# A change to a kernel

A Trainium2 kernel in Tile for eight cores. Each change is traced through the code before it is run; then its result is given, and at the end why.

## The inputs

From the reference program:

~~~python
D_MODEL = 1024
BATCH = 1
SEQ = 256
DEPTH = 1
HEAD_DIM = 64
MOBA_HEADS = 8
SB_HEADS = 8
MOBA_WIDTH = MOBA_HEADS * HEAD_DIM
SB_WIDTH = SB_HEADS * HEAD_DIM
MOBA_BLOCK = 256
MOBA_TOPK = 3
MOBA_Q_CHUNK = 16
SB_Q_BLOCK = 128
MEM_TOKENS = 256
X_HEADS = 4
X_HEAD_DIM = 128
X_WIDTH = X_HEADS * X_HEAD_DIM
D_FF = 4 * D_MODEL
IN_COLS = 3 * MOBA_WIDTH + 3 * SB_WIDTH + 2 * D_MODEL
RMS_EPS = 1e-6
NEG = -1e30
kernel_name = "hybrid_moba_stickbreak_gated_block"
_drawn_inputs = setup_float32
def setup_float32(seed: int = 0) -> dict:
    key = jax.random.key(0)
    ks = jax.random.split(key, 20)
    def w(k, shape, fan_in):
        return jax.random.normal(k, shape, jnp.float32) * (fan_in ** -0.5)
    def gain(k, shape):
        return 1.0 + 0.02 * jax.random.normal(k, shape, jnp.float32)
    L = DEPTH
    return {
        "x": jax.random.normal(ks[0], (BATCH, SEQ, D_MODEL), jnp.float32),
        "mem": jax.random.normal(ks[1], (BATCH, MEM_TOKENS, D_MODEL), jnp.float32),
        "g_mix": gain(ks[2], (L, D_MODEL)),
        "w_in": w(ks[3], (L, D_MODEL, IN_COLS), D_MODEL),
        "w_br_moba": w(ks[4], (L, MOBA_WIDTH, D_MODEL), MOBA_WIDTH),
        "w_br_sb": w(ks[5], (L, SB_WIDTH, D_MODEL), SB_WIDTH),
        "w_out": w(ks[6], (L, D_MODEL, D_MODEL), D_MODEL),
        "g_cross": gain(ks[7], (L, D_MODEL)),
        "g_mem": gain(ks[8], (L, D_MODEL)),
        "w_xq": w(ks[9], (L, D_MODEL, X_WIDTH), D_MODEL),
        "w_xkv": w(ks[10], (L, D_MODEL, 2 * X_WIDTH), D_MODEL),
        "w_xo": w(ks[11], (L, X_WIDTH, D_MODEL), X_WIDTH),
        "g_mlp": gain(ks[12], (L, D_MODEL)),
        "w_up": w(ks[13], (L, D_MODEL, D_FF), D_MODEL),
        "w_down": w(ks[14], (L, D_FF, D_MODEL), D_FF),
        "g_final": gain(ks[15], (D_MODEL,)),
    }
def setup_float32(seed=0):
    import zlib
    import numpy as np
    out = dict(_drawn_inputs(seed))
    spreads = {}
    factors = {'g_mix': 5.273, 'g_cross': 8.0, 'g_mem': 8.0, 'g_mlp': 9.989, 'g_final': 8.056}
    for name, (base, spread) in spreads.items():
        noise = np.random.default_rng([zlib.crc32(name.encode()), seed]).standard_normal(out[name].shape)
        drawn = base * np.exp(spread * noise) if base else spread * noise
        out[name] = __import__('jax').numpy.asarray(drawn.astype(out[name].dtype))
    for name, factor in factors.items():
        out[name] = (out[name] * factor).astype(out[name].dtype)
    return out
def setup_inputs():
    return {k: jnp.asarray(v).astype(jnp.bfloat16) for k, v in setup_float32(0).items()}
~~~

## The kernel

This version passes the check below.

~~~python
from concourse import mybir, bass
from concourse import masks
from concourse.libnrt import PhysicalAddress, get_dma_mask_from_physical, logical_to_physical_core_id
BF = mybir.dt.bfloat16
F16 = mybir.dt.float16
F32 = mybir.dt.float32
ACT = mybir.ActivationFunctionType
OP = mybir.AluOpType
AX = mybir.AxisListType
ALL8 = ("core_a", "core_b", "hbm")
GROUPS = [list(range(8))]
EPS = 1e-6
def input_shard_spec():
    return {
        "w_br_moba": (None, None, ALL8),
        "w_br_sb": (None, None, ALL8),
        "w_out": (None, ALL8, None),
        "w_xkv": (None, None, ALL8),
        "w_up": (None, None, ALL8),
        "w_down": (None, ALL8, None),
    }
def kernel(tc, ins, outs):
    nc = tc.nc
    out = outs[0]
    x_d, mem_d, w_in = ins["x"][0], ins["mem"][0], ins["w_in"][0]
    w_qkv = w_in[:, 0:3072].rearrange("(p k) (t j h c) -> p k t j h c", k=8, t=2, j=3, h=8)
    w_gate = w_in[:, 3072:5120].rearrange("(p k) (t s c) -> p k t s c", k=8, t=2, s=8)
    with tc.manual_schedule(), tc.sbuf_pool(name="sb", bufs=1) as sb, tc.psum_pool(name="ps", bufs=7) as psp, tc.psum_pool(name="pw", bufs=1) as pwp:
        def T(name, shape, dt):
            return sb.tile(shape, dt, name=name)
        def PS(name, shape, dt=F32):
            return psp.tile(shape, dt, name=name, tag="ps")
        e0 = T("e0", [128, 8, 256], F16)
        e1 = [T("e1a", [128, 8, 128], F16), T("e1b", [128, 8, 128], F16)]
        e2 = [T("e2a", [128, 8, 128], F16), T("e2b", [128, 8, 128], F16)]
        e4 = [T("e4a", [128, 8, 64], BF), T("e4b", [128, 8, 64], BF), T("e4c", [128, 8, 128], BF)]
        pieces = [(0, (0, 1, 2, 3)), (1, (0, 1, 2, 3)), (0, (4, 5, 6, 7)), (1, (4, 5, 6)), (1, (7,))]
        e5 = [T("e5" + "abcde"[n], [128, 8, 16 * len(cbs)], BF) for n, (h, cbs) in enumerate(pieces)]
        e6 = e0[:].bitcast(BF)
        shared = [t[:] for t in [e0] + e1 + e2 + e4 + e5]
        with tc.collective(replica_groups=GROUPS, shared_outs=shared, sems=15) as cc:
            sem = cc.sems
            def gather(i, dst, src):
                n = cc.remote_dma_broadcast_einops(dst[:], src, remote_sem=sem[i], repeat="R p f -> S p R f")
                cc.wait_inc(sem[i], n, acquire=[dst[:]])
            def alltoall(i, dst, src):
                n = cc.remote_dma_broadcast_einops(dst[:], src, remote_sem=sem[i], rearrange="R p S f -> S p R f")
                cc.wait_inc(sem[i], n, acquire=[dst[:]])
            def after(dma, inst):
                tc.add_manual_dep(dma.ins, inst.ins.name, mybir.DependencyInfo(mybir.DependencyClass.Sync, mybir.DependencyReason.DATA))
            x_t = T("x_t", [128, 2, 1024], BF)
            xv = x_d.rearrange("(t p) d -> p t d", p=128)
            pid_s = nc.sync.partition_id()
            nc.scalar.dma_start(out=x_t[:, 0], in_=xv[:, 0])
            nc.scalar.dma_start(out=x_t[:, 1], in_=xv[:, 1])
            gmix = T("gmix", [128, 8], BF)
            nc.scalar.dma_start(out=gmix[:], in_=ins["g_mix"][0].rearrange("(p k) -> p k", k=8))
            nc.scalar.preload_act_table_set("natural_log_exp_and_others")
            wqk = [None, None]
            for t in (1, 0):
                wqk[t] = T("wqk%d" % t, [128, 8, 2, 64], BF)
                for j in range(2):
                    nc.sync.dma_start(out=wqk[t][:, :, j], in_=w_qkv[:, :, t, j, bass.ds(pid_s, 1), :].rearrange("p k a c -> p k (a c)"))
            wv = T("wv", [128, 8, 2, 64], BF)
            for t in (1, 0):
                nc.sync.dma_start(out=wv[:, :, t], in_=w_qkv[:, :, t, 2, bass.ds(pid_s, 1), :].rearrange("p k a c -> p k (a c)"))
            wg = T("wg", [128, 8, 2, 128], BF)
            for t in range(2):
                nc.sync.dma_start(out=wg[:, :, t], in_=w_gate[:, :, t, bass.ds(pid_s, 1), :].rearrange("p k a c -> p k (a c)"))
            mem_t = T("mem_t", [128, 2, 1024], BF)
            nc.sync.dma_start(out=mem_t[:, 0], in_=mem_d[0:128, :])
            nc.sync.dma_start(out=mem_t[:, 1], in_=mem_d[128:256, :])
            wbr = T("wbr", [128, 8, 128], BF)
            nc.sync.dma_start(out=wbr[0:64], in_=ins["w_br_moba"][0].rearrange("(s d) c -> d s c", d=64))
            nc.sync.dma_start(out=wbr[64:128], in_=ins["w_br_sb"][0].rearrange("(s d) c -> d s c", d=64))
            gmem = T("gmem", [128, 8], BF)
            nc.sync.dma_start(out=gmem[:], in_=ins["g_mem"][0].rearrange("(p k) -> p k", k=8))
            glr = T("glr", [24, 128], BF)
            nc.sync.dma_start(out=glr[0:8], in_=ins["g_cross"][0].rearrange("(k p) -> k p", p=128))
            nc.sync.dma_start(out=glr[8:16], in_=ins["g_mlp"][0].rearrange("(k p) -> k p", p=128))
            nc.sync.dma_start(out=glr[16:24], in_=ins["g_final"][0:1024].rearrange("(k p) -> k p", p=128))
            wo = T("wo", [128, 1024], BF)
            nc.sync.dma_start(out=wo[:, 0:256], in_=ins["w_out"][0][:, 0:256])
            nones = T("nones", [128, 128], BF)
            nc.vector.memset(nones[:], -1.0)
            wz = T("wz", [128, 512], BF)
            nc.vector.memset(wz[:], 0.0)
            idb = T("idb", [128, 128], BF)
            masks.make_identity(nc, idb[:])
            id2 = T("id2", [128, 2, 256], BF)
            nc.vector.memset(id2[:], 0.0)
            ones_m = T("ones_m", [128, 128], BF)
            nc.vector.memset(ones_m[:], 1.0 / 1024)
            ones_h = T("ones_h", [128, 128], F16)
            nc.vector.memset(ones_h[:], 1.0)
            one = T("one", [1, 1], F32)
            nc.vector.memset(one[:], 1.0)
            epst = T("epst", [128, 1], F32)
            nc.vector.memset(epst[:], EPS)
            ngm = T("ngm", [128, 128], BF)
            nc.vector.memset(ngm[:], 0.0)
            slopes = T("slopes", [128, 8], F32)
            for h in range(8):
                nc.vector.memset(slopes[:, h:h + 1], 2.0 ** (-(h + 1)))
            nsuf = T("nsuf", [128, 128], BF)
            nc.gpsimd.affine_select(out=nsuf[:], in_=nones[:], pattern=[[-1, 128]], compare_op=OP.is_ge, fill=0.0, base=0, channel_multiplier=1)
            nc.gpsimd.affine_select(out=ngm[:], in_=ngm[:], pattern=[[1, 128]], compare_op=OP.is_gt, fill=-1e30, base=0, channel_multiplier=-1)
            ali = T("ali", [128, 384], F32)
            nc.gpsimd.iota(ali[:, 0:128], pattern=[[1, 128]], base=0, channel_multiplier=-1, allow_small_or_imprecise_dtypes=True)
            nc.gpsimd.iota(ali[:, 128:384], pattern=[[1, 256]], base=-128, channel_multiplier=-1, allow_small_or_imprecise_dtypes=True)
            nc.gpsimd.affine_select(out=ali[:, 0:128], in_=ali[:, 0:128], pattern=[[-1, 128]], compare_op=OP.is_ge, fill=-1e32, base=0, channel_multiplier=1)
            nc.gpsimd.affine_select(out=ali[:, 128:384], in_=ali[:, 128:384], pattern=[[-1, 256]], compare_op=OP.is_ge, fill=-1e32, base=128, channel_multiplier=1)
            pid_p = nc.gpsimd.partition_id()
            gmem_f = T("gmem_f", [128, 8], F32)
            slope = T("slope", [128, 1], F32)
            nc.gpsimd.tensor_copy(slope[:], slopes[:, bass.ds(pid_p, 1)])
            ali_b = T("ali_b", [128, 384], BF)
            nc.gpsimd.tensor_scalar(ali_b[:], ali[:], slope[:], None, op0=OP.mult)
            sel = T("sel", [128, 2, 32], BF)
            nc.gpsimd.tensor_copy(id2[:, 0, 0:128], idb[:])
            nc.gpsimd.tensor_copy(id2[:, 1, 128:256], idb[:])
            nc.gpsimd.tensor_copy(sel[:], id2[:, :, bass.ds(pid_p * 32, 32)])
            warm = pwp.tile([128, 512], F32, name="warm", tag="pw")
            def keep_warm(n):
                for _ in range(n):
                    nc.tensor.matmul(warm[:], nones[:], wz[:], start=True, stop=True)
            keep_warm(5)
            idf = T("idf", [128, 128], F32)
            nc.vector.tensor_copy(idf[:], idb[:])
            idh = T("idh", [128, 128], F16)
            nc.vector.tensor_copy(idh[:], idb[:])
            gmix_f = T("gmix_f", [128, 8], F32)
            junk = T("junk", [128, 1024], F32)
            xss = T("xss", [128, 2], F32)
            rstd = T("rstd", [128, 2], F32)
            junk2 = T("junk2", [128, 1024], BF)
            nc.vector.scalar_tensor_tensor(junk2[:], x_t[:, 0], 1.0 / 1024, x_t[:, 0], OP.mult, OP.mult, accum_out=xss[:, 0:1])
            nc.vector.tensor_copy(gmix_f[:], gmix[:])
            nc.scalar.activation(junk[:], x_t[:, 1], ACT.Square, scale=1.0 / 32, accum_out=xss[:, 1:2])
            xg = T("xg", [128, 8, 256], F16)
            pts = [PS("pt", [128, 2, 256], BF) for _ in range(4)]
            for t in range(2):
                for k in range(8):
                    nc.tensor.transpose(pts[k // 2][:, k % 2, t * 128:t * 128 + 128], x_t[:, t, k::8], idb[:])
            def evac_x(k):
                if k >= 6:
                    nc.scalar.activation(xg[:, k], pts[k // 2][:, k % 2], ACT.Copy, scale=gmix_f[:, k:k + 1])
                else:
                    nc.vector.tensor_scalar(xg[:, k], pts[k // 2][:, k % 2], gmix_f[:, k:k + 1], None, op0=OP.mult)
            nc.scalar.activation(rstd[:], xss[:], ACT.Ln, bias=epst[:])
            nc.scalar.activation(rstd[:], rstd[:], ACT.Exp, scale=-0.5)
            for k in (0, 1, 2, 3, 6, 7):
                evac_x(k)
            for k in (4, 5):
                evac_x(k)
            keep_warm(1)
            zps = PS("zps", [128, 384])
            nc.tensor.matmul(zps[:, 0:128], idb[:], ngm[:], start=True, stop=True)
            nc.tensor.matmul(zps[:, 256:384], idb[:], ngm[:], start=False, stop=True, skip_group_check=True)
            rps = PS("rps", [128, 256])
            qkp = {}
            def qk_mm(t, ks, first):
                for k in ks:
                    nc.tensor.matmul(qkp[t][:], wqk[t][:, k].rearrange("p j c -> p (j c)"), xg[:, k], start=(first and k == ks[0]), stop=(k == 5))
            qkp[1] = PS("qkp", [128, 256])
            qk_mm(1, (0, 1, 2), True)
            for t in range(2):
                nc.tensor.matmul(rps[:, t * 128:t * 128 + 128], rstd[:, t:t + 1].to_broadcast([128, 128]), idf[:], start=True, stop=True)
            qk_mm(1, (3, 6, 7, 4, 5), False)
            rbc = T("rbc", [128, 256], F32)
            nc.scalar.copy(rbc[:], rps[:])
            qTs = [T("qTa", [128, 256], F32), T("qTb", [128, 256], F16)]
            kTs = [T("kTa", [128, 256], F32), T("kTb", [128, 256], F16)]
            for t in (1, 0):
                if t == 0:
                    qkp[t] = PS("qkp", [128, 256])
                    qk_mm(0, (0, 1, 2, 3, 6, 7, 4, 5), True)
                r0 = 64 * t
                nc.vector.scalar_tensor_tensor(qTs[t][r0:r0 + 64], qkp[t][0:64], 0.125, rbc[0:64], OP.mult, OP.mult)
                nc.vector.tensor_tensor(kTs[t][r0:r0 + 64], qkp[t][64:128], rbc[64:128], op=OP.mult)
            sps = [PS("sps", [128, 128]), PS("sps", [128, 256])]
            nc.tensor.matmul(sps[1][:], idb[:], ali_b[:, 128:384], start=True, stop=True)
            nc.tensor.matmul(sps[0][:], idb[:], ali_b[:, 0:128], start=True, stop=True)
            nc.tensor.matmul(zps[:, 0:256], kTs[1][64:128, 0:128], qTs[1][64:128, :], start=False, stop=True, skip_group_check=True)
            nc.tensor.matmul(zps[:, 256:384], kTs[1][64:128, 128:256], qTs[1][64:128, 128:256], start=False, stop=True, skip_group_check=True)
            vps = [PS("vps", [128, 128]) for _ in range(2)]
            def v_mm(t):
                for k in range(8):
                    nc.tensor.matmul(vps[t][:], xg[:, k, t * 128:t * 128 + 128], wv[:, k].rearrange("p t c -> p (t c)"), start=(k == 0), stop=(k == 7))
            v_mm(0)
            nc.tensor.matmul(sps[1][:], qTs[0][0:64, 128:256], kTs[0][0:64, :], start=False, stop=True, skip_group_check=True)
            nc.tensor.matmul(sps[0][:], qTs[0][0:64, 0:128], kTs[0][0:64, 0:128], start=False, stop=True, skip_group_check=True)
            az = T("az", [128, 384], F32)
            l_t = T("l_t", [128, 384], F16)
            r_hi = T("r_hi", [128, 384], BF)
            r_lo = T("r_lo", [128, 384], BF)
            nmx = T("nmx", [128, 2], F32)
            prc = T("prc", [128, 2], F32)
            psum_ = T("psum_", [128, 2], F32)
            p_t = T("p_t", [128, 384], F16)
            a_t = T("a_t", [128, 384], F16)
            v_t = T("v_t", [128, 2, 128], F16)
            tsl = (slice(0, 128), slice(128, 384))
            def suffix(lh, lo, rh):
                nc.tensor.matmul(zps[:, 0:384], lh[:], rh[:], start=False, stop=True, skip_group_check=True)
                nc.tensor.matmul(zps[:, 128:256], lo[:], rh[:, 256:384], start=False, stop=True, skip_group_check=True)
            def gate_mm(t, ks):
                for k in ks:
                    nc.tensor.matmul(gps[t][:], wg[:, k, t], xg[:, k], start=(k == 0), stop=(k == 7))
            r_f = T("r_f", [128, 384], F32)
            nc.scalar.activation(az[:], zps[:], ACT.Abs)
            nc.vector.tensor_scalar(r_f[:], zps[:], 0.0, None, op0=OP.max)
            nc.scalar.activation(az[:], az[:], ACT.Exp, scale=-1.0)
            nc.scalar.activation(l_t[:], az[:], ACT.Ln, bias=1.0)
            nc.vector.tensor_copy(r_hi[:], r_f[:])
            for t in (1, 0):
                nc.vector.tensor_reduce(nmx[:, t:t + 1], sps[t][:], axis=AX.X, op=OP.max, negate=True)
            nc.vector.tensor_tensor(r_lo[:], r_f[:], r_hi[:], op=OP.subtract)
            gps = [PS("gps", [128, 256]), PS("gps", [128, 256])]
            v_mm(1)
            suffix(nsuf, nones, r_hi)
            suffix(nsuf, nones, l_t)
            suffix(nsuf, nones, r_lo)
            nc.scalar.activation(v_t[:, 0], vps[0][:], ACT.Copy, scale=rstd[:, 0:1])
            for t in (1, 0):
                nc.scalar.activation(p_t[:, tsl[t]], sps[t][:], ACT.Exp, bias=nmx[:, t:t + 1], accum_out=psum_[:, t:t + 1])
                nc.vector.reciprocal(prc[:, t:t + 1], psum_[:, t:t + 1])
                nc.vector.tensor_scalar(p_t[:, tsl[t]], p_t[:, tsl[t]], prc[:, t:t + 1], None, op0=OP.mult)
            nc.scalar.activation(v_t[:, 1], vps[1][:], ACT.Copy, scale=rstd[:, 1:2])
            nc.scalar.activation(a_t[:], zps[:], ACT.Exp)
            mss = T("mss", [128, 3], F32)
            nc.scalar.activation(junk[:], mem_t[:, 0], ACT.Square, accum_out=mss[:, 0:1])
            nc.scalar.preload_act_table_set("sigmoid_and_others")
            ptp = [PS("ptp", [128, 128], F16), PS("ptp", [128, 256], F16)]
            pT = T("pT", [128, 384], F16)
            for i in range(2):
                nc.tensor.transpose(ptp[1][:, 128 * i:128 * i + 128], p_t[:, 128 + 128 * i:256 + 128 * i], idh[:])
            nc.vector.tensor_copy(pT[:, 128:384], ptp[1][:])
            gate_mm(0, range(0, 4))
            nc.tensor.transpose(ptp[0][:], p_t[:, 0:128], idh[:])
            nc.vector.tensor_copy(pT[:, 0:128], ptp[0][:])
            gate_mm(0, range(4, 6))
            gt = T("gt", [128, 2, 256], F32)
            def gate_act(t):
                nc.vector.tensor_tensor(gt[:, t], gps[t][:], rbc[:], op=OP.mult)
                nc.scalar.activation(gt[:, t], gt[:, t], ACT.Sigmoid)
            ops = [PS("ops", [128, 128]) for _ in range(2)]
            o_t = [T("o_ta", [128, 128], F16), T("o_tb", [128, 128], F16)]
            for h in range(2):
                for r0, src in ((64, a_t), (0, pT)):
                    nc.tensor.matmul(ops[h][r0:r0 + 64, :], v_t[:, 0, r0:r0 + 64], src[:, 128 * h:128 * h + 128], start=True, stop=(h == 0), tile_position=(0, r0))
                    if h == 1:
                        nc.tensor.matmul(ops[h][r0:r0 + 64, :], v_t[:, 1, r0:r0 + 64], src[:, 256:384], start=False, stop=True, tile_position=(0, r0))
                i_o = nc.vector.tensor_copy(o_t[h][:], ops[h][:])
                gather(1 + h, e1[h], o_t[h][:])
            nc.gpsimd.tensor_copy(gmem_f[:], gmem[:])
            after(nc.sync.dma_start(out=wo[:, 256:1024], in_=ins["w_out"][0][:, 256:1024]), i_o)
            wxkv = T("wxkv", [128, 8, 128], BF)
            nc.sync.dma_start(out=wxkv[:], in_=ins["w_xkv"][0].rearrange("(p k) c -> p k c", k=8))
            wxq = T("wxq", [128, 8, 512], BF)
            wxq_d = ins["w_xq"][0].rearrange("(k p) c -> p k c", p=128)
            for ks in (slice(0, 2), slice(2, 4), slice(4, 6)):
                nc.sync.dma_start(out=wxq[:, ks], in_=wxq_d[:, ks])
            mrs = T("mrs", [128, 2], F32)
            mg = T("mg", [128, 8, 256], F16)
            mps = [None] * 4
            gate_mm(0, range(6, 8))
            def mem_sq(h):
                hs = slice(512 * h, 512 * h + 512)
                nc.vector.scalar_tensor_tensor(junk2[:, hs], mem_t[:, 1, hs], 1.0, mem_t[:, 1, hs], OP.mult, OP.mult, accum_out=mss[:, 1 + h:2 + h])
            gate_act(0)
            mem_sq(0)
            gate_mm(1, range(8))
            def mem_tr(i):
                if i == 0:
                    mps[i] = pwp.tile([128, 2, 256], BF, name="mps_w", tag="pw")
                else:
                    mps[i] = PS("mps", [128, 2, 256], BF)
                for k in range(2):
                    for u in range(2):
                        nc.tensor.transpose(mps[i][:, k, u * 128:u * 128 + 128], mem_t[:, u, 2 * i + k::8], idb[:])
            mem_tr(0)
            glp = PS("glp", [128, 24], BF)
            nc.tensor.transpose(glp[:], glr[:], idb[0:24, 0:24])
            gl = T("gl", [128, 24], BF)
            def evac_mem(k, eng):
                if eng is nc.vector:
                    nc.vector.tensor_scalar(mg[:, k], mps[k // 2][:, k % 2], gmem_f[:, k:k + 1], None, op0=OP.mult)
                else:
                    nc.scalar.activation(mg[:, k], mps[k // 2][:, k % 2], ACT.Copy, scale=gmem_f[:, k:k + 1])
            gate_act(1)
            nc.scalar.preload_act_table_set("natural_log_exp_and_others")
            nc.vector.tensor_copy(gl[:], glp[:])
            mem_sq(1)
            nc.vector.tensor_tensor(mss[:, 1:2], mss[:, 1:2], mss[:, 2:3], op=OP.add)
            nc.scalar.activation(mrs[:], mss[:, 0:2], ACT.Ln, scale=1.0 / 1024, bias=epst[:])
            nc.scalar.activation(mrs[:], mrs[:], ACT.Exp, scale=-0.5)
            mrs_h = T("mrs_h", [128, 2], F16)
            mrs_l = T("mrs_l", [128, 2], F16)
            m0 = T("m0", [128, 256], F16)
            m1 = T("m1", [128, 256], F16)
            m_t = T("m_t", [128, 256], F16)
            for h in range(2):
                yps = [PS("yps", [128, 128]) for t in range(2)]
                for s in range(8):
                    for t in range(2):
                        nc.tensor.matmul(yps[t][:], wbr[64 * t:64 * t + 64, s], e1[h][64 * t:64 * t + 64, s], start=(s == 0), stop=(s == 7), tile_position=(64 * t, 0))
                ts = slice(128 * h, 128 * h + 128)
                nc.vector.tensor_tensor(m0[:, ts], yps[0][:], gt[:, 0, ts], op=OP.mult)
                nc.vector.tensor_tensor(m1[:, ts], yps[1][:], gt[:, 1, ts], op=OP.mult)
                nc.vector.tensor_tensor(m_t[:, ts], m0[:, ts], m1[:, ts], op=OP.add)
            mem_tr(1)
            nc.vector.tensor_copy(mrs_h[:], mrs[:])
            nc.vector.tensor_tensor(mrs_l[:], mrs[:], mrs_h[:], op=OP.subtract)
            evac_mem(0, nc.vector)
            xp = [T("xpa", [128, 8, 4, 32], F16), T("xpb", [128, 8, 4, 32], F16)]
            wps = {}
            for h in range(2):
                for j in range(2):
                    wps[h, j] = PS("wp_", [128, 4, 128])
                    for c in range(4):
                        cb = 4 * j + c
                        nc.tensor.matmul(wps[h, j][:, c], wo[:, 128 * cb:128 * cb + 128], m_t[:, 128 * h:128 * h + 128], start=True, stop=True)
            def evac_w(copy, h, j):
                return copy(xp[j][:, 4 * h:4 * h + 4].rearrange("p s c t -> p c s t"), wps[h, j][:].rearrange("p c (s t) -> p c s t", s=4))
            for h in range(2):
                evac_w(nc.scalar.copy, h, 0)
                i_xp = evac_w(nc.vector.tensor_copy, h, 1)
            for j in range(2):
                alltoall(3 + j, e2[j], xp[j][:].rearrange("p s c t -> p s (c t)"))
            mem_tr(2)
            mem_tr(3)
            for k in (3, 2, 4, 5):
                evac_mem(k, nc.scalar)
            for k in (1, 6, 7):
                evac_mem(k, nc.vector)
            kvps = PS("kvps", [128, 256])
            def kv_mm(ks):
                for k in ks:
                    nc.tensor.matmul(kvps[:], wxkv[:, k], mg[:, k], start=(k == 0), stop=(k == 5))
            mrp = PS("mrp", [128, 256])
            for u in range(2):
                for v, m in enumerate((mrs_h, mrs_l)):
                    nc.tensor.matmul(mrp[:, u * 128:u * 128 + 128], m[:, u:u + 1].to_broadcast([128, 128]), idh[:], start=(v == 0), stop=(v == 1))
            mrbc = T("mrbc", [128, 256], F32)
            nc.scalar.copy(mrbc[:], mrp[:])
            after(nc.sync.dma_start(out=wxq[:, 6:8], in_=wxq_d[:, 6:8]), i_xp)
            xt = [PS("xta", [128, 4, 32]), PS("xtb", [128, 4, 32])]
            x1g = T("x1g", [128, 8, 32], F16)
            sq = T("sq", [128, 8, 32], BF)
            for h in range(2):
                for c in range(4):
                    cb = 4 * h + c
                    for u in range(2):
                        nc.tensor.matmul(xt[h][:, c], x_t[:, u, 128 * cb:128 * cb + 128], sel[:, u], start=(c == 0 and u == 0), stop=True, skip_group_check=True)
            kv_mm((0, 3, 1, 2, 4, 6, 7, 5))
            kv_t = T("kv_t", [128, 256], F16)
            def x1_half(h):
                for r in range(8):
                    nc.tensor.matmul(xt[h][:].rearrange("p c t -> p (c t)"), idh[:], e2[h][:, r], start=False, stop=True, skip_group_check=True)
                hs = slice(4 * h, 4 * h + 4)
                if h == 1:
                    nc.scalar.activation(sq[:, hs], xt[h][:], ACT.Square)
                nc.vector.tensor_tensor(x1g[:, hs], xt[h][:], gl[:, hs].unsqueeze(2).to_broadcast([128, 4, 32]), op=OP.mult)
                if h == 0:
                    nc.scalar.activation(sq[:, hs], xt[h][:], ACT.Square)
            i_kv = nc.vector.tensor_tensor(kv_t[:], kvps[:], mrbc[:], op=OP.mult)
            gather(0, e0, kv_t[:])
            x1_half(0)
            x1_half(1)
            wxo = T("wxo", [128, 4, 1024], BF)
            wxo_d = ins["w_xo"][0].rearrange("(k p) c -> p k c", p=128)
            for i in range(4):
                d = nc.sync.dma_start(out=wxo[:, :, 256 * i:256 * i + 256], in_=wxo_d[:, :, 256 * i:256 * i + 256])
                if i == 0:
                    after(d, i_kv)
            wup = T("wup", [128, 8, 512], BF)
            wup_d = ins["w_up"][0].rearrange("(k p) c -> p k c", p=128)
            for ks in (slice(0, 2), slice(4, 5)):
                nc.sync.dma_start(out=wup[:, ks], in_=wup_d[:, ks])
            q2p = PS("q2p", [128, 4, 32])
            def q2_mm(ks):
                for k in ks:
                    for h in range(4):
                        nc.tensor.matmul(q2p[:, h], wxq[:, k, 128 * h:128 * h + 128], x1g[:, k], start=(k == 0 and h == 0), stop=(k == 7), skip_group_check=True)
            ssp = PS("ssp", [128, 32])
            def ss_mm(ks):
                for k in ks:
                    nc.tensor.matmul(ssp[:], ones_m[:], sq[:, k], start=(k == 0), stop=(k == 7))
            q2_mm(range(0, 4))
            ss_mm(range(8))
            q2_mm(range(4, 8))
            r1 = T("r1", [128, 32], F32)
            q2T = T("q2T", [128, 4, 32], F16)
            nc.scalar.activation(r1[:], ssp[:], ACT.Ln, bias=epst[:])
            nc.scalar.activation(r1[:], r1[:], ACT.Exp, scale=-0.5)
            nc.vector.scalar_tensor_tensor(q2T[:], q2p[:], 128 ** -0.5, r1[:].unsqueeze(1).to_broadcast([128, 4, 32]), OP.mult, OP.mult)
            s2p = PS("s2p", [128, 256])
            for h in range(4):
                nc.tensor.matmul(s2p[32 * h:32 * h + 32, :], q2T[:, h], e0[:, h], start=True, stop=True, tile_position=(0, 32 * h))
            vx = T("vx", [128, 4, 2, 128], F16)
            vtp = [PS("vtp", [128, 2, 2, 128], F16) for _ in range(2)]
            for h in range(4):
                for m in range(2):
                    nc.tensor.transpose(vtp[h // 2][:, h % 2, m], e0[:, 4 + h, 128 * m:128 * m + 128], idh[:])
            nm2 = T("nm2", [128, 1], F32)
            nc.vector.tensor_reduce(nm2[:], s2p[:], axis=AX.X, op=OP.max, negate=True)
            nc.vector.tensor_copy(vx[:, 0:2], vtp[0][:])
            p2 = T("p2", [128, 256], F16)
            l2 = T("l2", [128, 1], F32)
            nc.scalar.activation(p2[:], s2p[:], ACT.Exp, bias=nm2[:], accum_out=l2[:])
            nc.scalar.copy(vx[:, 2:4], vtp[1][:])
            nc.vector.reciprocal(l2[:], l2[:])
            p2tp = PS("p2tp", [128, 2, 128], F16)
            for m in range(2):
                nc.tensor.transpose(p2tp[:, m], p2[:, 128 * m:128 * m + 128], idh[:])
            dl = T("dl", [128, 128], F16)
            nc.vector.tensor_scalar(dl[:], idh[:], l2[:], None, op0=OP.mult)
            lbp = PS("lbp", [128, 128])
            nc.tensor.matmul(lbp[:], ones_h[:], dl[:], start=True, stop=True)
            p2T = T("p2T", [128, 2, 128], F16)
            nc.vector.tensor_copy(p2T[:], p2tp[:])
            o2p = PS("o2p", [128, 4, 32])
            for h in range(4):
                for m in range(2):
                    nc.tensor.matmul(o2p[:, h], vx[:, h, m], p2T[:, m, 32 * h:32 * h + 32], start=(m == 0), stop=(m == 1))
            lb = T("lb", [128, 4, 32], F32)
            nc.scalar.copy(lb[:], lbp[:].rearrange("p (h t) -> p h t", h=4))
            o2T = T("o2T", [128, 4, 32], F16)
            nc.vector.tensor_tensor(o2T[:], o2p[:], lb[:], op=OP.mult)
            warm = pwp.tile([128, 512], F32, name="warm2", tag="pw")
            keep_warm(2)
            hblocks = [(0, 1), (4, 5), (2, 3, 6, 7)]
            h3 = [T("h3" + "abc"[n], [128, len(cbs), 32], BF) for n, cbs in enumerate(hblocks)]
            sq2 = T("sq2", [128, 8, 2, 2, 16], BF)
            i_h3 = []
            def x2_blocks(n, o, c0):
                j = c0 // 4
                for cb in (c0, c0 + 1):
                    for h in range(4):
                        nc.tensor.matmul(xt[j][:, cb % 4], wxo[:, h, 128 * cb:128 * cb + 128], o2T[:, h], start=False, stop=True, skip_group_check=True)
                i_h3.append(nc.vector.tensor_tensor(h3[n][:, o:o + 2], xt[j][:, c0 % 4:c0 % 4 + 2], gl[:, 8 + c0:10 + c0].unsqueeze(2).to_broadcast([128, 2, 32]), op=OP.mult))
            for n, cbs in enumerate(hblocks):
                for o in range(0, len(cbs), 2):
                    x2_blocks(n, o, cbs[o])
                gather((5, 6, 12)[n], e4[n], h3[n][:].rearrange("p c t -> p (c t)"))
            for j in range(2):
                nc.scalar.activation(sq2[:, 4 * j:4 * j + 4].rearrange("p c h i t -> p (c h) i t"), xt[j][:].rearrange("p c (h t) -> p (c h) t", h=2).unsqueeze(2).to_broadcast([128, 8, 2, 16]), ACT.Square)
            for k in (5, 2, 3, 6, 7):
                d = nc.sync.dma_start(out=wup[:, k], in_=wup_d[:, k])
                if k in (5, 6):
                    after(d, i_h3[0 if k == 5 else 3])
            wdn = T("wdn", [128, 4, 1024], BF)
            wdn_d = ins["w_down"][0].rearrange("(k p) c -> p k c", p=128)
            for i in range(4):
                fs, cs = slice(2 * (i % 2), 2 * (i % 2) + 2), slice(512 * (i // 2), 512 * (i // 2) + 512)
                nc.sync.dma_start(out=wdn[:, fs, cs], in_=wdn_d[:, fs, cs])
            keep_warm(1)
            ups = [PS("ups", [128, 256]) for _ in range(4)]
            u2 = T("u2", [128, 4, 256], BF)
            u_r = T("u_r", [128, 4, 256], BF)
            def up_mm(n):
                cbs = hblocks[n]
                e4v = e4[n][:].rearrange("p r (c t) -> p c r t", c=len(cbs))
                order = [(i, f) for i in range(min(2, len(cbs))) for f in range(4)] + [(i, f) for f in range(4) for i in range(2, len(cbs))]
                for i, f in order:
                        k = cbs[i]
                        nc.tensor.matmul(ups[f][:], wup[:, k, 128 * f:128 * f + 128], e4v[:, i], start=(k == 0), stop=(k == 7))
            up_mm(0)
            ss2p = PS("ss2p", [128, 32])
            for k in range(8):
                nc.tensor.matmul(ss2p[:].rearrange("p (h t) -> p h t", h=2), ones_m[:], sq2[:, k, :, 0], start=(k == 0), stop=(k == 7))
            d2 = T("d2", [128, 32], F32)
            nc.vector.tensor_scalar(d2[:], ss2p[:], EPS, None, op0=OP.add)
            x2d = T("x2d", [128, 8, 32], F32)
            x2d_h = T("x2d_h", [128, 8, 32], BF)
            x2d_l = T("x2d_l", [128, 8, 32], BF)
            for j in range(2):
                nc.vector.tensor_tensor(x2d[:, 4 * j:4 * j + 4], xt[j][:], d2[:].unsqueeze(1).to_broadcast([128, 4, 32]), op=OP.mult)
            ez = T("ez", [128, 32], F32)
            nc.vector.scalar_tensor_tensor(ez[:], d2[:], EPS, d2[:], OP.mult, OP.mult)
            ezr = T("ezr", [1, 2, 8, 16], F32)
            nc.vector.tensor_copy(ezr[:], ez[0:1].rearrange("p (h t) -> p h t", h=2).unsqueeze(2).to_broadcast([1, 2, 8, 16]))
            nc.gpsimd.tensor_copy(x2d_h[:], x2d[:])
            nc.gpsimd.tensor_tensor(x2d_l[:], x2d[:], x2d_h[:], op=OP.subtract)
            def rows_ms(dst, sq_, cbs):
                for cb in cbs:
                    for g in range(4):
                        nc.tensor.matmul(dst[32 * g:32 * g + 32], sq_(cb).rearrange("p i t -> p (i t)"), ones_m[:, 0:1], start=False, stop=(cb == 7), tile_position=(0, 32 * g), skip_group_check=True)
            up_mm(1)
            up_mm(2)
            for f in range(4):
                nc.scalar.activation(u_r[:, f], ups[f][:], ACT.Relu)
                nc.vector.tensor_tensor(u2[:, f], u_r[:, f], u_r[:, f], op=OP.mult)
            u2v = u2[:].rearrange("p f (s h t) -> p f h s t", s=8, h=2)
            p5 = [T("p5" + "abcde"[n], [128, 8, len(cbs), 16], BF) for n, (h, cbs) in enumerate(pieces)]
            for n, (h, cbs) in enumerate(pieces):
                tiles = [cbs[i:i + 2] for i in range(0, len(cbs), 2)]
                dps = [PS("dps", [128, len(bs), 128]) for bs in tiles]
                for fs in (((0,), (1,), (2,), (3,)) if n == 0 else ((0, 1), (2, 3)) if n < 3 else ((0, 1, 2, 3),)):
                    for dp, bs in zip(dps, tiles):
                        for i, cb in enumerate(bs):
                            for f in fs:
                                nc.tensor.matmul(dp[:, i].rearrange("p (s t) -> p s t", s=8), wdn[:, f, 128 * cb:128 * cb + 128], u2v[:, f, h], start=(f == 0 and i == 0), stop=(f == 3), skip_group_check=True)
                for m, (dp, bs) in enumerate(zip(dps, tiles)):
                    dst = p5[n][:, :, 2 * m:2 * m + len(bs)].rearrange("p s b t -> p b s t")
                    (nc.vector.tensor_copy if m else nc.scalar.copy)(dst, dp[:].rearrange("p b (s t) -> p b s t", s=8))
                alltoall((7, 8, 9, 13, 14)[n], e5[n], p5[n][:].rearrange("p s b t -> p s (b t)"))
            zp = [[PS("zp", [128, 4, 16]) for q in range(2)] for h in range(2)]
            def preload(h):
                for q in range(2):
                    for v, part in enumerate((x2d_h, x2d_l)):
                        nc.tensor.matmul(zp[h][q][:], idb[:], part[:, 4 * q:4 * q + 4, 16 * h:16 * h + 16], start=(v == 0), stop=True, skip_group_check=True)
            sq3 = [T("sq3" + "ab"[h], [128, 8, 2, 16], BF) for h in range(2)]
            zg = [T("zg" + "ab"[h], [128, 8, 2, 16], BF) for h in range(2)]
            fin = [T("fin" + "ab"[h], [128, 256], BF) for h in range(2)]
            r3 = [T("r3" + "ab"[h], [128, 1], F32) for h in range(2)]
            r3p, zr = {}, {}
            def zsum(n):
                h, cbs = pieces[n]
                q, o = cbs[0] // 4, cbs[0] % 4
                for r in range(8):
                    nc.tensor.matmul(zp[h][q][:, o:o + len(cbs)].rearrange("p c t -> p (c t)"), idb[:], e5[n][:, r], start=False, stop=True, skip_group_check=True)
            def square_gain(h, q):
                qs = slice(4 * q, 4 * q + 4)
                zv = zp[h][q][:].unsqueeze(2).to_broadcast([128, 4, 2, 16])
                nc.scalar.activation(sq3[h][:, qs], zv, ACT.Square)
                nc.vector.tensor_tensor(zg[h][:, qs], zv, gl[:, 16 + 4 * q:20 + 4 * q].unsqueeze(2).unsqueeze(3).to_broadcast([128, 4, 2, 16]), op=OP.mult)
            def sums(h, q):
                if q == 0:
                    r3p[h] = PS("r3p", [128, 1])
                    nc.tensor.matmul(r3p[h][:], ezr[:, h].rearrange("p c t -> p (c t)"), one[:], start=True, stop=True, skip_group_check=True)
                rows_ms(r3p[h], lambda cb: sq3[h][:, cb], range(4 * q, 4 * q + 4))
            def to_rows(h):
                zr[h] = [PS("zr", [128, 128]) for _ in range(2)]
                for cb in range(8):
                    g, j = cb // 2, cb % 2
                    nc.tensor.matmul(zr[h][j][32 * g:32 * g + 32], zg[h][:, cb].rearrange("p i t -> p (i t)"), idb[:], start=True, stop=True, tile_position=(0, 32 * g), skip_group_check=True)
            def norm(h):
                nc.scalar.activation(r3[h][:], r3p[h][:], ACT.Ln)
                nc.scalar.activation(r3[h][:], r3[h][:], ACT.Exp, scale=-0.5)
            def finish(h):
                nc.vector.tensor_scalar(fin[h][:, 0:128], zr[h][0][:], r3[h][:], None, op0=OP.mult)
                nc.scalar.activation(fin[h][:, 128:256], zr[h][1][:], ACT.Copy, scale=r3[h][:])
            preload(0)
            zsum(0)
            square_gain(0, 0)
            preload(1)
            zsum(2)
            square_gain(0, 1)
            zsum(1)
            square_gain(1, 0)
            sums(0, 0)
            zsum(3)
            sums(0, 1)
            norm(0)
            zsum(4)
            square_gain(1, 1)
            to_rows(0)
            finish(0)
            sums(1, 0)
            sums(1, 1)
            norm(1)
            to_rows(1)
            finish(1)
            for arm in tc.SwitchCoreId([mybir.EngineType.Pool]):
                rank = arm.logical % 8
                masks_ = []
                for r in range(8):
                    src = logical_to_physical_core_id(arm.logical - rank + r, arm.node_id_4)
                    dst = logical_to_physical_core_id(arm.logical - rank, arm.node_id_4)
                    masks_.append(get_dma_mask_from_physical(src, dst))
                to = PhysicalAddress.from_phys(dst, node_id=arm.node_id_4)
                n_in = sum(bin(m).count("1") for m in masks_)
                for h in range(2):
                    for g in range(4):
                        cc.remote_dma(e6[32 * g + 16 * h:32 * g + 16 * h + 16, rank], fin[h][32 * g:32 * g + 16], remote_sem=sem[10 + h], pid=to.pnc, routing_id=to.rid, dma_engine_mask=masks_[rank])
                if rank == 0:
                    for h in range(2):
                        cc.wait_inc(sem[10 + h], 4 * n_in, acquire=[e0[32 * g + 16 * h:32 * g + 16 * h + 16] for g in range(4)])
            ov = out[0].rearrange("(r h t) (g j) -> h g t r j", h=2, t=16, g=4)
            for h in range(2):
                for g in range(4):
                    (nc.scalar if g % 2 else nc.sync).dma_start(out=ov[h, g], in_=e6[32 * g + 16 * h:32 * g + 16 * h + 16])
~~~

## The check

Each version is built for the chip and then run in the instruction-level simulator with its race detector on. The run must end, and the outputs must be finite and agree with the reference within bounds. A version can fail by a data race, a semaphore race, a deadlock, NaN or inf, wrong values, a read of memory that it has not written, or a refusal by the build. The simulator fills memory that was never written with NaN and refuses most reads of bytes that still belong to an earlier tile. Tile gives a tile its slot at its first write; tiles of one tag take their slots in the order in which the code first writes them, while other ready work may be reordered; a deadlock over slots is found when the kernel is built.

## Change 1, to the kernel above

~~~diff
--- before.py
+++ after.py
@@ -36,8 +36,8 @@
         e4 = [T("e4a", [128, 8, 64], BF), T("e4b", [128, 8, 64], BF), T("e4c", [128, 8, 128], BF)]
         pieces = [(0, (0, 1, 2, 3)), (1, (0, 1, 2, 3)), (0, (4, 5, 6, 7)), (1, (4, 5, 6)), (1, (7,))]
         e5 = [T("e5" + "abcde"[n], [128, 8, 16 * len(cbs)], BF) for n, (h, cbs) in enumerate(pieces)]
-        e6 = e0[:].bitcast(BF)
-        shared = [t[:] for t in [e0] + e1 + e2 + e4 + e5]
+        e6 = T("e6", [32, 8, 1024], BF)
+        shared = [t[:] for t in [e0] + e1 + e2 + e4 + e5 + [e6]]
         with tc.collective(replica_groups=GROUPS, shared_outs=shared, sems=15) as cc:
             sem = cc.sems
             def gather(i, dst, src):
@@ -119,7 +119,8 @@
             sel = T("sel", [128, 2, 32], BF)
             nc.gpsimd.tensor_copy(id2[:, 0, 0:128], idb[:])
             nc.gpsimd.tensor_copy(id2[:, 1, 128:256], idb[:])
-            nc.gpsimd.tensor_copy(sel[:], id2[:, :, bass.ds(pid_p * 32, 32)])
+            nc.gpsimd.tensor_copy(sel[:], id2[:].rearrange("p u (k e) -> p u k e", e=8)[:, :, :, bass.ds(pid_p, 1)].rearrange("p u k e -> p u (k e)"))
+            nc.gpsimd.memset(e6[:].rearrange("p r j -> p (r j)").bitcast(F32), 0.0)
             warm = pwp.tile([128, 512], F32, name="warm", tag="pw")
             def keep_warm(n):
                 for _ in range(n):
@@ -322,7 +323,7 @@
                         cb = 4 * j + c
                         nc.tensor.matmul(wps[h, j][:, c], wo[:, 128 * cb:128 * cb + 128], m_t[:, 128 * h:128 * h + 128], start=True, stop=True)
             def evac_w(copy, h, j):
-                return copy(xp[j][:, 4 * h:4 * h + 4].rearrange("p s c t -> p c s t"), wps[h, j][:].rearrange("p c (s t) -> p c s t", s=4))
+                return copy(xp[j][:, :, :, 16 * h:16 * h + 16].rearrange("p s c t -> p c s t"), wps[h, j][:].rearrange("p c (t s) -> p c s t", s=8))
             for h in range(2):
                 evac_w(nc.scalar.copy, h, 0)
                 i_xp = evac_w(nc.vector.tensor_copy, h, 1)
@@ -574,11 +575,10 @@
                 n_in = sum(bin(m).count("1") for m in masks_)
                 for h in range(2):
                     for g in range(4):
-                        cc.remote_dma(e6[32 * g + 16 * h:32 * g + 16 * h + 16, rank], fin[h][32 * g:32 * g + 16], remote_sem=sem[10 + h], pid=to.pnc, routing_id=to.rid, dma_engine_mask=masks_[rank])
+                        cc.remote_dma(e6[16 * h:16 * h + 16, rank, 256 * g:256 * g + 256], fin[h][32 * g:32 * g + 16], remote_sem=sem[10 + h], pid=to.pnc, routing_id=to.rid, dma_engine_mask=masks_[rank])
                 if rank == 0:
                     for h in range(2):
-                        cc.wait_inc(sem[10 + h], 4 * n_in, acquire=[e0[32 * g + 16 * h:32 * g + 16 * h + 16] for g in range(4)])
-            ov = out[0].rearrange("(r h t) (g j) -> h g t r j", h=2, t=16, g=4)
+                        cc.wait_inc(sem[10 + h], 4 * n_in, acquire=[e6[16 * h:16 * h + 16]])
+            ov = out[0].rearrange("(h t r) j -> h t r j", h=2, r=8)
             for h in range(2):
-                for g in range(4):
-                    (nc.scalar if g % 2 else nc.sync).dma_start(out=ov[h, g], in_=e6[32 * g + 16 * h:32 * g + 16 * h + 16])
+                nc.sync.dma_start(out=ov[h], in_=e6[16 * h:16 * h + 16])
~~~

### Trace

1. The diff, hunk by hunk.
 - Hunk 1: `e6` stops being a bf16 view of `e0` and becomes its own tile `[32, 8, 1024]` BF, 16384 bytes per partition, appended to `shared`.
 - Hunk 2: `sel` takes every eighth column of `id2`, starting at `pid_p`; Pool gains a memset of `e6`.
 - Hunk 3: `evac_w` changes which tokens of `wps` go to which `s` slot of `xp`.
 - Hunk 4: the final remote DMA targets, the `acquire` list, the view `ov` and the output DMAs change; semaphores 10 and 11 keep their counts.

2. Space for `e6`. The e-tiles take 20480 bytes. The large others include `wxq`, `wxo`, `wup` and `wdn` at 8192 each, and `x_t`, `mem_t`, `wg`, `xg`, `mg`, `junk`, `wqk`, `xp` and `p5` at 4096 each. With the rest, a sum of about 143 KB comes out; with `e6`, about 159 KB. The Trainium skill's SBUF page gives about 208 KiB usable per partition. This fits with wide margin.

3. Which tokens does core s own now? In `evac_w`, the source `"p c (t s) -> p c s t", s=8` splits 128 columns into t = 0..15 and s = 0..7, so column = 8t + s of half h. The destination `xp[j][:, :, :, 16 * h:16 * h + 16]` viewed as `p c s t` has shape [128, 4, 8, 16], equal to the source. Core 0, h=0, t=0 gets token 0; core 3, h=0, t=7 gets token 59 in local slot 7; core 7, h=1, t=15 gets token 255 in local slot 31. In general local slot L = 16h + t holds token 8L + s.

4. Is `xp` fully written before it is sent? The four calls h, j in {0,1} write t 0..15 and 16..31 of both tiles, over all s and c. Each `alltoall` comes after both halves of its tile. Every byte of `[128, 8, 4, 32]` has a writer. Each operand has a partition dim and three free dims, the count of the old form. The PSUM source steps 8 fp32 along t, which costs speed and not correctness; only reads are strided there.

5. Does the residual pick the same tokens? `sel` views 256 columns as k = 0..31, e = 8, picks e = pid, giving column 8k + pid. For pid=3, k=7 this is column 59; for pid=7, k=31 it is 255. Columns 0..127 of `id2[:, 0]` and 128..255 of `id2[:, 1]` hold the identity, so `x_t[:, u]` times `sel[:, u]` summed over u gives token 8k + pid. That equals step 3, so x and the exchanged sum line up in `xt`.

6. Is the `sel` operand legal? After slicing, the pattern is [256, 2], [8, 32], [1, 1] with offset pid. Joining `(k e)` with e of size 1 leaves 32 elements at step 8, expressible as one dimension. The starting element is bf16 at a multiple of 2 bytes, and both operands are in SBUF on Pool. Whether the builder's rearrange joins a size-1 dim whose step does not nest is not visible; the printed pattern has a valid joined form. The `id2` copies act per partition, so each Q7 core reads only its own 16 partitions.

7. The memset: `[32, 8, 1024]` bf16 flattened is [32, 8192], bitcast to F32 [32, 4096], start partition 0, in SBUF, on Pool. Legal, and it covers all 16384 bytes.

8. Can the memset on core 0 overwrite or race with rows that a peer sends? It precedes `nc.gpsimd.tensor_copy(gmem_f[:], gmem[:])` on Pool. `evac_mem` reads `gmem_f` on VectorE and ScalarE, so those wait on Pool's completion of that copy. The Trainium skill's PSUM page gives the GpSimdE queue as strict FIFO, and its GPSIMD page counts an instruction complete only when all eight cores finish, so the Pool count reaching that copy includes the memset. `evac_mem` feeds `mg`, `kvps`, `kv_t` and `gather(0, ...)`. A peer needs core 0's part of `e0` before `s2p`, then `o2T`, `h3`, and eventually `fin`. Every final remote write therefore follows core 0's memset.

9. Do peers still write into live bytes elsewhere? The target is `e6` on the rank-0 core only, from `dst` of rank 0. `e6` has no other reader than the output DMAs, while `e0` is now free of the old reuse. Sending to all 32 partitions of the symmetric tile relies on its listing in `shared`, where it stands.

10. Destinations of the final writes. `zr[h][j]` row 32g + 16i + t holds column block 2g + j, so `fin[h][32g:32g+16]` is [16, 256]: token t, output columns 256g..256g+255. The target `e6[16h:16h+16, rank, 256g:256g+256]` is also [16, 256]. First: h=0, g=0, rank 0 fills partitions 0..15, row 0, columns 0..255. Last: h=1, g=3, rank 7 fills partitions 16..31, row 7, columns 768..1023. Two h, eight ranks and four g tile all of `e6` without overlap.

11. Semaphores: each rank posts four DMAs per h on `sem[10 + h]`, with masks unchanged, so rank 0's wait of `4 * n_in` is still the whole sum. One `acquire` of `e6[16h:16h+16]` covers exactly the partitions that the four old acquires split. No other transfer uses index 10 or 11: gathers and exchanges use 0 to 9 and 12 to 14.

12. Output rows: `"(h t r) j -> h t r j"` with h=2, r=8 gives row 128h + 8t + r, which is 8(16h + t) + r, the token of step 3. `ov[h]` is [16, 8, 1024], as is its source. The DMA for h=0 reads partitions 0..15, h=1 reads 16..31, each behind its acquire on core 0.

13. On ranks 1 to 7 no acquire runs. Do the output DMAs read unwritten bytes there? The Pool memset of step 7 wrote all of `e6` locally, so those cores read zeros that Tile orders through the memset. Finite values result, and the old form also stored non-final data from those ranks.

14. Do stages between depend on token order? `u2v` splits local columns as `(s h t)`, `sq2` and `x2d` split the 32 slots as h and t, and both use local slots, not global tokens. Cross-attention has no mask over query position. Causal parts finish before `wps`. Nothing else names a global token.

15. Weighing: the token map agrees in its three places, counts match, and every byte has a writer. The riskiest new access is the memset of `e6` against remote writes, closed by `gmem_f` on Pool feeding `evac_mem` and then `gather(0, e0, kv_t[:])`. The remaining doubt is a builder refusal of the size-1 join in `sel`. The forecast is a pass.

Verdict before the run: it passes the check (chance of passing: 85 in 100).

### Result

The version passed the check.

## Why change 1 passed

A near version read memory that it had not written, or went out of bounds:

~~~text
concourse.bass_interp.WorkerFailure: Worker process crashed during simulation: 2 (exit code 1), 3 (exit code 1), 4 (exit code 1), 5 (exit code 1), 6 (exit code 1), 8 (exit code 1)
Worker 2 raised ValueError: e0_105: access pattern [[32768, 4], [256, 128], [1, 256]] at element offset 0, with 2-byte elements, spans bytes [0, 65536) of each partition, counted from the tensor's first byte there, but the tensor's bytes there are [0, 4096). On trn2 a run past the end does not wrap into the next partition: it lands on whatever is allocated after the tensor in the same one. Keep the access inside the tensor, or allocate one tensor that covers the whole range
[cut]
~~~

From that version to this one:

~~~diff
--- before.py
+++ after.py
@@ -37,6 +37,6 @@
         pieces = [(0, (0, 1, 2, 3)), (1, (0, 1, 2, 3)), (0, (4, 5, 6, 7)), (1, (4, 5, 6)), (1, (7,))]
         e5 = [T("e5" + "abcde"[n], [128, 8, 16 * len(cbs)], BF) for n, (h, cbs) in enumerate(pieces)]
-        e6 = e0[:].bitcast(BF)
-        shared = [t[:] for t in [e0] + e1 + e2 + e4 + e5]
+        e6 = T("e6", [32, 8, 1024], BF)
+        shared = [t[:] for t in [e0] + e1 + e2 + e4 + e5 + [e6]]
         with tc.collective(replica_groups=GROUPS, shared_outs=shared, sems=15) as cc:
             sem = cc.sems
@@ -121,4 +121,5 @@
             nc.gpsimd.tensor_copy(id2[:, 1, 128:256], idb[:])
             nc.gpsimd.tensor_copy(sel[:], id2[:].rearrange("p u (k e) -> p u k e", e=8)[:, :, :, bass.ds(pid_p, 1)].rearrange("p u k e -> p u (k e)"))
+            nc.gpsimd.memset(e6[:].rearrange("p r j -> p (r j)").bitcast(F32), 0.0)
             warm = pwp.tile([128, 512], F32, name="warm", tag="pw")
             def keep_warm(n):
@@ -575,9 +576,9 @@
                 for h in range(2):
                     for g in range(4):
-                        cc.remote_dma(e6[64 * h + 16 * g:64 * h + 16 * g + 16, rank], fin[h][32 * g:32 * g + 16], remote_sem=sem[10 + h], pid=to.pnc, routing_id=to.rid, dma_engine_mask=masks_[rank])
+                        cc.remote_dma(e6[16 * h:16 * h + 16, rank, 256 * g:256 * g + 256], fin[h][32 * g:32 * g + 16], remote_sem=sem[10 + h], pid=to.pnc, routing_id=to.rid, dma_engine_mask=masks_[rank])
                 if rank == 0:
                     for h in range(2):
-                        cc.wait_inc(sem[10 + h], 4 * n_in, acquire=[e0[64 * h:64 * h + 64]])
-            ov = out[0].rearrange("(h k) (g j) -> h g k j", h=2, g=4)
+                        cc.wait_inc(sem[10 + h], 4 * n_in, acquire=[e6[16 * h:16 * h + 16]])
+            ov = out[0].rearrange("(h t r) j -> h t r j", h=2, r=8)
             for h in range(2):
-                nc.sync.dma_start(out=ov[h], in_=e6[64 * h:64 * h + 64].rearrange("(g t) r j -> g (t r) j", g=4))
+                nc.sync.dma_start(out=ov[h], in_=e6[16 * h:16 * h + 16])
~~~

The place where this layout could most easily break is the output DMA, which must gather each token's 1024 columns. Here `e6 = T("e6", [32, 8, 1024], BF)` puts token slot 16h + t on partition 16h + t, with rank and columns inside its row. So `in_=e6[16 * h:16 * h + 16]` takes partitions from dim 0 only, and 8 × 1024 elements, 16384 bytes, are the whole row.

In the near version `e6` was a view of `e0`, 2048 bf16 elements per partition. It read `e6[64 * h:64 * h + 64].rearrange("(g t) r j -> g (t r) j", g=4)`. Merging t, a partition step, with r left dim 0 as g: the message prints `[[32768, 4], [256, 128], [1, 256]]`. Dim 0 steps 16 partitions (16 × 2048 = 32768), and 128 × 256 elements make 65536 bytes in one partition, where the tensor has 4096.

The deciding rule stands in the message and in the Trainium skill's DMA page: the partition comes from dim 0, and later steps run on inside that row.

The new remote writes, `e6[16 * h:16 * h + 16, rank, 256 * g:256 * g + 256]`, fill that tile without overlap, and `acquire=[e6[16 * h:16 * h + 16]]` covers each read on rank 0. A chip run of either version is not run.

The trace in hindsight. The forecast was right. Steps 10 and 12 carry it: each remote write lands on [16, 256], and the output source matches `ov[h]` at [16, 8, 1024]. Neither step states that an SBUF access takes its partitions from dim 0 alone, which is the risk that the near version met; the printed slices satisfy it. Recounted: token 59 for slot 7 on core 3, 16384 bytes for `e6`, about 143 thousand bytes before it, semaphore indices 0 to 9 and 12 to 14 for the others. One sentence of step 11 is false as written: the four old acquires named 64 partitions of `e0`, 32g + 16h to 32g + 16h + 15 for each g, while the new one names only partitions 16h to 16h + 15 of `e6`. That is enough, because by step 10 all the remote writes of that h land on those 16 partitions. The result settles step 6's doubt about the size-1 join in `sel`, a guess about the builder, for this build.

To carry over. When a change regroups an SBUF tile for a DMA, multiply out the later dims and compare them with one partition's row: a dim that merges partitions with columns, as `(t r)` did, runs past the row, while moving that data into the free axis keeps partitions in dim 0.
